# A change to a kernel

A Trainium2 kernel in Tile for eight cores. Each change is traced through the code before it is run; then its result is given, and at the end why.

## The inputs

From the reference program:

~~~python
D_MODEL = 2048
BATCH = 1
SEQ = 256
DEPTH = 2
GRID_W = 64
N_MIXERS = 2
N_SSM_LAYERS = (DEPTH + N_MIXERS - 1) // N_MIXERS
N_NA_LAYERS = DEPTH // N_MIXERS
EXPAND = 2
SSM_D_INNER = EXPAND * D_MODEL
SSM_HEAD_DIM = 64
SSM_HEADS = SSM_D_INNER // SSM_HEAD_DIM
SSM_GROUPS = 8
SSM_STATE = 128
SSM_CONV_W = 7
SSM_CHUNK = 128
SSM_CONV_DIM = SSM_D_INNER + 2 * SSM_GROUPS * SSM_STATE
SSM_IN_DIM = SSM_D_INNER + SSM_CONV_DIM + 2 * SSM_HEADS
NA_D_INNER = EXPAND * D_MODEL
NA_HEAD_DIM = 128
NA_HEADS = NA_D_INNER // NA_HEAD_DIM
NA_WIN_H = 8
NA_WIN_W = 16
NA_IN_DIM = 4 * NA_D_INNER
NORM_EPS = 1e-5
DT_MIN = 1e-3
DT_MAX = 1e-1
kernel_name = "bidir_ssd_natten_hybrid"
_drawn_inputs = setup_float32
def setup_float32(seed: int = 0) -> dict:
    key = jax.random.key(0)
    ks = jax.random.split(key, 16)
    f32 = jnp.float32
    NS, NN = N_SSM_LAYERS, N_NA_LAYERS
    x = jax.random.normal(ks[0], (BATCH, SEQ, D_MODEL), f32)
    norm_w = 1.0 + 0.02 * jax.random.normal(ks[1], (DEPTH, D_MODEL), f32)
    ssm_w_in = jax.random.normal(ks[2], (NS, D_MODEL, SSM_IN_DIM), f32) * D_MODEL ** -0.5
    ssm_conv_w = jax.random.normal(ks[3], (NS, SSM_CONV_W, SSM_CONV_DIM), f32) * SSM_CONV_W ** -0.5
    ssm_conv_b = 0.02 * jax.random.normal(ks[4], (NS, SSM_CONV_DIM), f32)
    dt0 = jnp.exp(jax.random.uniform(ks[5], (NS, 2, SSM_HEADS), f32,
                                     np.log(DT_MIN), np.log(DT_MAX)))
    ssm_dt_bias = dt0 + jnp.log(-jnp.expm1(-dt0))
    ssm_A_log = jnp.log(jax.random.uniform(ks[6], (NS, 2, SSM_HEADS), f32, 1.0, 16.0))
    ssm_D = 1.0 + 0.1 * jax.random.normal(ks[7], (NS, SSM_HEADS), f32)
    ssm_norm_w = 1.0 + 0.02 * jax.random.normal(ks[8], (NS, SSM_D_INNER), f32)
    ssm_w_out = jax.random.normal(ks[9], (NS, SSM_D_INNER, D_MODEL), f32) * SSM_D_INNER ** -0.5
    na_w_in = jax.random.normal(ks[10], (NN, D_MODEL, NA_IN_DIM), f32) * D_MODEL ** -0.5
    na_rpb = 0.1 * jax.random.normal(ks[11], (NN, NA_HEADS, 2 * NA_WIN_H - 1, 2 * NA_WIN_W - 1), f32)
    na_w_out = jax.random.normal(ks[12], (NN, NA_D_INNER, D_MODEL), f32) * NA_D_INNER ** -0.5
    final_norm_w = 1.0 + 0.02 * jax.random.normal(ks[13], (D_MODEL,), f32)
    return {"x": x, "norm_w": norm_w, "ssm_w_in": ssm_w_in, "ssm_conv_w": ssm_conv_w,
            "ssm_conv_b": ssm_conv_b, "ssm_dt_bias": ssm_dt_bias, "ssm_A_log": ssm_A_log,
            "ssm_D": ssm_D, "ssm_norm_w": ssm_norm_w, "ssm_w_out": ssm_w_out,
            "na_w_in": na_w_in, "na_rpb": na_rpb, "na_w_out": na_w_out,
            "final_norm_w": final_norm_w}
def setup_float32(seed=0):
    import zlib
    import numpy as np
    out = dict(_drawn_inputs(seed))
    spreads = {}
    factors = {}
    for name, (base, spread) in spreads.items():
        noise = np.random.default_rng([zlib.crc32(name.encode()), seed]).standard_normal(out[name].shape)
        drawn = base * np.exp(spread * noise) if base else spread * noise
        out[name] = __import__('jax').numpy.asarray(drawn.astype(out[name].dtype))
    for name, factor in factors.items():
        out[name] = (out[name] * factor).astype(out[name].dtype)
    return out
def setup_inputs():
    return {k: jnp.asarray(v).astype(jnp.bfloat16) for k, v in setup_float32(0).items()}
~~~

## The kernel

This version passes the check below. Parts that the changes do not touch are left out, as marked.

~~~python
import numpy as np
import ml_dtypes
from concourse import mybir, bass
F32 = mybir.dt.float32
BF = mybir.dt.bfloat16
ALU = mybir.AluOpType
ACT = mybir.ActivationFunctionType
AX = mybir.AxisListType
EPE, EACT, EDVE = mybir.EngineType.PE, mybir.EngineType.Activation, mybir.EngineType.DVE
GROUPS = [list(range(8))]
RN2 = 2048.0**0.5
SHARD8 = ("core_a", "core_b", "hbm")
def input_shard_spec():
# ... lines 14 to 34 stand in the diff
    nc = tc.nc
    PE, DVE, SC, PL, SP = nc.tensor, nc.vector, nc.scalar, nc.gpsimd, nc.sync
    x = ins["x"][0]
# ... lines 38 to 44 stand in the diff
    t_sel = nc.inline_tensor(sel_np, name="cst_sel")
    with (
        tc.sbuf_pool(name="cst", bufs=1) as cst,
        tc.sbuf_pool(name="wts", bufs=1) as wts,
        tc.sbuf_pool(name="act", bufs=1) as act,
        tc.sbuf_pool(name="wrk", bufs=2) as wrk,
        tc.psum_pool(name="ps", bufs=1) as ps,
        tc.manual_schedule(engines={EPE, EACT, EDVE}),
    ):
        def psum(shape, dt, name, tag="mm"):
            return ps.tile(shape, dt, name=name, tag=tag, bufs=4 if tag == "mm" else 2)
        def wk(shape, dt, name, tag=None, bufs=2):
# ... lines 57 to 86 stand in the diff
        SP.dma_start(out=wC[:], in_=w1[:, :, ds(pid * 128 + 9216, 128)])
        wz = wts.tile([128, 16, 512], BF, name="wz", tag="w", bufs=5)
        for q in range(4):
            SP.dma_start(out=wz[:, 4 * q : 4 * q + 4, :], in_=w1[:, 4 * q : 4 * q + 4, ds(pid * 512, 512)])
        crow = cst.tile([8, 768], BF, name="crow")
        cw = ins["ssm_conv_w"][0]
        cbv = ins["ssm_conv_b"]
        PL.dma_start(out=crow[0:7, 0:512], in_=cw[:, ds(pid * 512, 512)])
        PL.dma_start(
            out=crow[0:7, 512:768].rearrange("p (q c) -> p q c", q=2),
            in_=cw[:, 4096:6144].rearrange("i (q c) -> i q c", q=2)[:, :, ds(pid * 128, 128)],
        )
        PL.dma_start(out=crow[7:8, 0:512], in_=cbv[:, ds(pid * 512, 512)])
        PL.dma_start(
            out=crow[7:8, 512:768].rearrange("p (q c) -> p q c", q=2),
            in_=cbv[:, 4096:6144].rearrange("i (q c) -> i q c", q=2)[:, :, ds(pid * 128, 128)],
        )
        dtbias = cst.tile([128, 2, 8], BF, name="dtbias")
        alog = cst.tile([128, 2, 8], BF, name="alog")
        PL.dma_start(out=dtbias[:], in_=ins["ssm_dt_bias"][0][:, ds(pid * 8, 8)].partition_broadcast(128))
        PL.dma_start(out=alog[:], in_=ins["ssm_A_log"][0][:, ds(pid * 8, 8)].partition_broadcast(128))
# ... lines 108 to 115 stand in the diff
        PL.memset(ones[:], 1.0)
        rows2 = cst.tile([6, 128], BF, name="rows2")
        SC.dma_start(out=rows2[0:2, :], in_=ins["norm_w"][1, ds(pid * 256, 256)].rearrange("(a b) -> a b", b=128))
# ... lines 119 to 126 stand in the diff
        SP.dma_start(out=xres[:], in_=xr[:, :, ds(pid * 256, 256)])
        wo1 = wts.tile([128, 8, 4, 256], BF, name="wo1", tag="w", bufs=5)
        w1o = ins["ssm_w_out"][0].rearrange("(r t p) c -> p r t c", p=128, t=4)
        for r in range(4):
            SP.dma_start(out=wo1[:, 2 * r : 2 * r + 2], in_=w1o[:, 2 * r : 2 * r + 2])
        SC.preload_act_table_set("natural_log_exp_and_others")
        def warm(n, name):
            p = psum([128, 512], F32, f"warm{name}", tag="aux")
            for i in range(n):
                PE.matmul(p[:], wu[:, 0:128], wu[:], start=(i == 0), stop=(i == n - 1))
        warm(8, "a")
        ident32 = cst.tile([128, 128], F32, name="ident32")
        SC.activation(ident32[:], ident, ACT.Copy)
        pads = []
        for idx in range(6):
            pad = act.tile([128, 262], BF, name=f"pad{idx}")
            PL.memset(pad[:, 0:3], 0.0)
            PL.memset(pad[:, 259:262], 0.0)
            pads.append(pad)
        hp = cst.tile([128, 2], F32, name="hp")
        PL.memset(hp[:], -0.5)
        def rs_from_parts(parts, n, name):
            w = parts.shape[1]
            k = int(np.prod(parts.shape[2:]))
            ss = wk([128, w], F32, name + "_ss", bufs=1)
            jk = wk(list(parts.shape), F32, name + "_jk", bufs=1)
            for c in range(w):
                SC.activation(jk[:, c], parts[:, c], ACT.Copy, bias=n * 1e-5 / k, accum_out=ss[:, c : c + 1])
            r = act.tile([128, w], F32, name=name)
            PL.tensor_tensor(r[:], ss[:], hp[:, 0:w], ALU.pow)
            return r
        def bcast(dst, dsth, r, name):
            n = r.shape[1]
            p = psum([128, n * 128], F32, name + "_ps", tag="aux")
            for c in range(n):
                PE.matmul(
                    p[:, c * 128 : (c + 1) * 128],
                    r[:, c : c + 1].to_broadcast([128, 128]),
                    ident32[:],
                    start=True,
# ... lines 167 to 202 stand in the diff
                    PE.matmul(
                        px[t],
                        wx[:, kt, t * 128 : (t + 1) * 128],
                        uT[:, kt, :],
# ... lines 207 to 235 stand in the diff
                PE.matmul(
                    pdt[:, c, :],
                    uT[:, kt, c * 128 : (c + 1) * 128],
                    wdt[:, kt, :, :].rearrange("p a b -> p (a b)"),
# ... lines 240 to 263 stand in the diff
            eng.tensor_tensor(
                rr[c][:, d],
                (triB if d else triF).unsqueeze(1).to_broadcast([128, 8, 128]),
                dtAb[:, c, d * 8 : d * 8 + 8].unsqueeze(2).to_broadcast([128, 8, 128]),
# ... lines 268 to 294 stand in the diff
            for q in range(2):
                p = psum([128, 4, 128], F32, f"pE{c}{q}", tag="aux")
                PE.matmul(p[:], Mf, R[0, c][:, 4 * q : 4 * q + 4, :], start=True, stop=False)
                PE.matmul(p[:], Mb, R[1, c][:, 4 * q : 4 * q + 4, :], start=False, stop=True)
                SC.activation(e[:, 4 * q : 4 * q + 4, :], p[:], ACT.Exp)
            E.append(e)
        pbc = [psum([128, 256], F32, f"pbc{i}") for i in range(2)]
        def bcproj(idx, wt):
            for kt in range(16):
                PE.matmul(pbc[idx][:], wt[:, kt, :], uT[:, kt, :], start=(kt == 0), stop=(kt == 15))
        xs = [act.tile([128, 256], BF, name=f"xs{t}") for t in range(4)]
# ... lines 306 to 327 stand in the diff
                    g[:], pads[idx][:, i : i + 256], ccol[:, idx, i : i + 1], g[:], ALU.mult, ALU.add
                )
        def run(gen, n=99):
# ... lines 331 to 374 stand in the diff
            tk = slice(c * 128, (c + 1) * 128)
            pz[c, tp] = psum([128, 2, 128], F32, f"pz{c}{tp}")
            for kt in range(16):
                for t in (2 * tp, 2 * tp + 1):
                    PE.matmul(
                        pz[c, tp][:, t % 2, :],
                        wz[:, kt, t * 128 : (t + 1) * 128],
                        uT[:, kt, tk],
                        start=(kt == 0 and t % 2 == 0),
                        stop=(kt == 15 and t % 2 == 1),
                    )
        zst = {}
        def zgate(c, tp):
# ... lines 388 to 400 stand in the diff
            p = psum([128, 512], BF, f"pxt{c}", tag="tp")
            for t in range(4):
                PE.transpose(p[:, t * 128 : (t + 1) * 128], xs[t][:, c * 128 : (c + 1) * 128], ident)
            xall = act.tile([128, 4, 8, 64], BF, name=f"xall{c}", tag="r4", bufs=2)
            SC.activation(xall[:, 0].rearrange("p h e -> p (h e)"), p[:], ACT.Copy)
            xt[c] = xall
        def xscale(key, c, eng):
            n, sc = {"f": (1, dt[:, c, 0:8]), "b": (2, dt[:, c, 8:16]), "o": (3, dto[:, c, :])}[key]
            xx = xt[c][:, n]
            eng.tensor_tensor(
                xx, xt[c][:, 0], sc.unsqueeze(2).to_broadcast([128, 8, 64]), ALU.mult
# ... lines 412 to 416 left out
        def cbmat(c):
            p = psum([128, 256], F32, f"pcb{c}", tag="aux")
            PE.matmul(p[:], BT[:, c * 128 : (c + 1) * 128], CT[:], start=True, stop=True)
            m = act.tile([128, 128], BF, name=f"cbX{c}")
            SC.activation(m[:], p[:, (1 - c) * 128 : (2 - c) * 128], ACT.Copy)
            cbx[c] = m
            pcb[c] = p
        def gmat(c, eng):
            for key, tri in (("F", triF), ("B", triB)):
                if key not in eng:
                    continue
                m = wk([128, 128], BF, "cbm", bufs=4)
                DVE.tensor_tensor(m[:], pcb[c][:, c * 128 : (c + 1) * 128], tri, ALU.mult)
                g = act.tile([128, 8, 128], BF, name=f"G{key}{c}", tag="g2", bufs=6)
                eng[key].tensor_tensor(g[:], E[c][:], m[:].unsqueeze(1).to_broadcast([128, 8, 128]), ALU.mult)
                G[key, c] = g
        yo = {}
        def yother(c):
            p = psum([128, 512], F32, f"pyo{c}", tag="tp")
            PE.matmul(p[:], cbx[1 - c][:], xd["o", 1 - c].rearrange("p h e -> p (h e)"), start=True, stop=True)
            o = act.tile([128, 8, 64], BF, name=f"yo{c}")
            DVE.tensor_tensor(
                o[:],
                p[:].rearrange("p (h e) -> p h e", h=8),
                eu[:, 2 + c, :].unsqueeze(2).to_broadcast([128, 8, 64]),
                ALU.mult,
            )
            yo[c] = o
        py = {}
        def ymat(c):
            tk = slice(c * 128, (c + 1) * 128)
            p = psum([128, 4, 128], F32, f"py{c}")
            for t in range(4):
                PE.matmul(p[:, t, :], dgD[:, t, :], xs[t][:, tk], start=(t == 0), stop=False)
            for h in range(8):
                o = p[64 * (h % 2) : 64 * (h % 2) + 64, h // 2, :]
                PE.matmul(o, xd["f", c][:, h, :], G["F", c][:, h, :], start=False, stop=False)
                PE.matmul(o, xd["b", c][:, h, :], G["B", c][:, h, :], start=False, stop=False)
            for t in range(4):
                PE.matmul(
                    p[:, t, :],
                    yo[c][:, 2 * t : 2 * t + 2, :].rearrange("p h e -> p (h e)"),
                    ident,
# ... lines 460 to 463 left out
        Yall = [act.tile([128, 2, 8, 256], BF, name=f"Yall{c}", tag="y8", bufs=2) for c in range(2)]
# ... lines 465 to 469 left out
        def load_w2(i, parts, gate):
            if i not in wq:
                wq[i] = wts.tile([128, 2, 8, 512], BF, name=f"w2_{i}", tag="w", bufs=5)
            w = wq[i]
            for q in parts:
                m, hf = q // 2, q % 2
                if gate is not None:
                    DVE.tensor_copy(w[0:1, m, 4 * hf, 0:1], gate)
                SP.dma_start(
                    out=w[:, m, 4 * hf : 4 * hf + 4, :],
                    in_=w2[:, m, 4 * hf : 4 * hf + 4, ds(pid * 512 + 4096 * i, 512)],
# ... lines 481 to 485 left out
        def proj(i, c, lo=0, hi=16, heads=range(4)):
            key = (i, c, heads[0])
            if key not in pp:
                pp[key] = psum([128, len(heads), 128], F32, f"pq{i}{c}{heads[0]}")
            p = pp[key]
            for n in range(lo, hi):
                m, r = korder[n]
                for j, h in enumerate(heads):
                    PE.matmul(
# ... lines 495 to 502 left out
        with tc.collective(
            replica_groups=GROUPS,
            shared_outs=[y[:, tp] for y in Yall for tp in range(2)] + [t[:] for t in S1all + Hall + S2all],
            sems=10,
        ) as cc:
            def bc(dst, src, k):
                n = cc.remote_dma_broadcast_einops(dst, src, remote_sem=cc.sems[k], repeat="R p f -> S p R f")
# ... lines 510 to 512 left out
            def ysend(c, tp):
                for t in (2 * tp, 2 * tp + 1):
                    DVE.scalar_tensor_tensor(
                        ysb[c][:, t, :], py[c][:, t, :], cols[:, 18 + t : 19 + t], zst[c][:, t, :], ALU.mult, ALU.mult
                    )
                bc(Yall[c][:, tp], ysb[c][:, 2 * tp : 2 * tp + 2, :].rearrange("p t f -> p (t f)"), 2 * c + tp)
            def ysquare(c):
                yg = wk([128, 4, 128], BF, "yg", bufs=1)
                DVE.tensor_tensor(yg[:], py[c][:], zst[c][:], ALU.mult)
                sq = wk([128, 4, 128], BF, "sq", bufs=2)
                SC.activation(sq[:], yg[:], ACT.Square)
                ysq[c] = sq
            def ystat(c):
                pss = psum([128, 1], F32, f"pss{c}", tag="aux")
                for t in range(4):
                    PE.matmul(pss[:], ysq[c][:, t, :], ones[:], start=(t == 0), stop=(t == 3))
# ... lines 529 to 539 stand in the diff
            xscale("b", 1, PL)
            xscale("f", 0, DVE)
# ... lines 542 to 549 stand in the diff
            ysend(0, 0)
            ysend(0, 1)
# ... lines 552 to 558 stand in the diff
            ysend(1, 0)
            ysquare(0)
            ystat(0)
# ... lines 562 to 567 stand in the diff
                    ph[c] = psum([128, 256], F32, f"ph{c}")
                for n in range(lo, hi):
                    tp, r, t = n // 16, n // 2 % 8, n % 2 + n // 16 * 2
                    PE.matmul(
                        ph[c][:],
                        Yall[c][:, tp, r, (t % 2) * 128 : (t % 2 + 1) * 128],
# ... lines 574 to 579 left out
            def hmake(c):
                rs1[c] = rs_from_parts(S1all[c][:].rearrange("p r c -> p c r"), 4096.0, f"rs1{c}")
                hb[c] = wk([128, 256], BF, "hb")
                DVE.scalar_tensor_tensor(hb[c][:], ph[c][:], rs1[c][:], xres[:, c, :], ALU.mult, ALU.add)
            def hsend(c):
                pht = psum([128, 2, 128], BF, f"pht{c}", tag="tp")
                for m in range(2):
                    PE.transpose(pht[:, m, :], hb[c][:, m * 128 : (m + 1) * 128], ident)
                hs = act.tile([128, 256], BF, name=f"hs{c}")
                DVE.tensor_scalar(hs[:, 0:128], pht[:, 0, :], cols[:, 16:17], None, ALU.mult)
                SC.activation(hs[:, 128:256], pht[:, 1, :], ACT.Copy, scale=cols[:, 17:18])
                bc(Hall[c][:], hs[:], 6 + c)
                DVE.scalar_tensor_tensor(hres[:, c, :], ph[c][:], rs1[c][:], xres[:, c, :], ALU.mult, ALU.add)
                s2 = act.tile([128, 1], F32, name=f"s2{c}")
                junk2 = wk([128, 256], BF, "junk2", "jb", 1)
                SC.activation(junk2[:], hres[:, c, :], ACT.Square, accum_out=s2[:])
                bc(S2all[c][:], s2[:], 8 + c)
                return hs
            o1(0, 0, 32)
            ystat(1)
            hmake(0)
            o1(1, 0, 6)
            hs = hsend(0)
            load_w2(2, (1, 2), hs[0:1, 0:1])
            o1(1, 6, 32)
            hmake(1)
            proj(1, 0, 0, 2)
            hs = hsend(1)
# ... lines 608 to 613 stand in the diff
            for r in range(4):
                DVE.tensor_copy(wo2[0:1, 2 * r, 0, 0:1], gate)
                SP.dma_start(out=wo2[:, 2 * r : 2 * r + 2], in_=w2o[:, 2 * r : 2 * r + 2])
        kT = act.tile([128, 4, 2, 128], BF, name="kT", tag="g2", bufs=6)
        vall = act.tile([128, 2, 512], BF, name="vall", tag="g2", bufs=6)
        v = []
# ... lines 620 to 623 left out
        def vproj(c, lo, hi):
            if lo == 0:
                pvs[c] = psum([128, 512], F32, f"pv{c}")
            pv = pvs[c]
            for n in range(lo, hi):
                m, r = korder[n]
                PE.matmul(
                    pv[:], Hall[c][:, r, m * 128 : (m + 1) * 128], wq[2][:, m, r, :], start=(n == 0), stop=(n == 15)
                )
            if hi < 16:
                return
            vt = vall[:, c]
            SC.activation(vt, pv[:], ACT.Copy, scale=r2[c][:])
            v.append(vt)
        def kevac(c):
# ... lines 639 to 690 stand in the diff
        Fall = [
            wts.tile([128, 8, 129], F32, name="Fall0", tag="wbc", bufs=2),
            wts.tile([128, 2, 8, 65], F32, name="Fall1", tag="wbc", bufs=2),
        ]
        qT = {}
        en = {}
        def qevac(c):
            qT[c] = act.tile([128, 4, 128], BF, name=f"qT{c}", tag="g2", bufs=6)
            DVE.tensor_tensor(
                qT[c][:], pp[0, c, 0][:], rs2b[:, c, :].unsqueeze(1).to_broadcast([128, 4, 128]), ALU.mult
            )
        def scores(c, hh):
            p = psum([128, 2, 256], F32, f"pS{c}{hh}", tag="tp")
            for j in range(2):
                h = 2 * hh + j
                PE.matmul(
                    p[:, j, :], qT[c][:, h, :], kT[:, h].rearrange("p c t -> p (c t)"), start=True, stop=True
                )
            s = wk([128, 2, 256], F32, "s", "f2", 3)
            DVE.scalar_tensor_tensor(
# ... lines 711 to 717 stand in the diff
            nm = wk([128, 2], F32, "nm")
            DVE.tensor_reduce(nm[:], s[:], AX.X, ALU.max, negate=True)
            return s, nm
        def exps(sn):
            s, nm = sn
            e = wk([128, 2, 256], BF, "e")
            den = wk([128, 2], F32, "den")
            for j in range(2):
                SC.activation(e[:, j, :], s[:, j, :], ACT.Exp, bias=nm[:, j : j + 1], accum_out=den[:, j : j + 1])
            return e, den
        def normalise(c, hh, ed):
            e, den = ed
            rd = wk([128, 2], F32, "rd")
            DVE.reciprocal(rd[:], den[:])
            n = act.tile([128, 2, 256], BF, name=f"en{c}{hh}", tag="dg", bufs=5)
            for j in range(2):
                DVE.tensor_scalar(n[:, j, :], e[:, j, :], rd[:, j : j + 1], None, ALU.mult)
            en[c, hh] = n
        def gate_z(c, h0, nh):
            zg = wk([128, nh, 128], F32, "zg", "f1", 4)
            DVE.tensor_tensor(
                zg[:], pp[3, c, h0][:], rs2h[:, c, :].unsqueeze(1).to_broadcast([128, nh, 128]), ALU.mult
            )
            zt = wk([128, nh, 128], F32, "zt", "f1", 4)
            SC.activation(zt[:], zg[:], ACT.Tanh)
            return zg, zt
        def gate_z2(c, h0, nh, zgt):
            zg, zt = zgt
            zz = wk([128, nh, 128], F32, "zz", bufs=2)
            DVE.scalar_tensor_tensor(zz[:], zt[:], 1.0, zg[:], ALU.add, ALU.mult)
            return zz
        PT = {}
        def ptrans(c, hh):
            pT = psum([128, 2, 2, 128], BF, f"pPT{c}{hh}", tag="aux")
            for j in range(2):
                for kb in range(2):
                    PE.transpose(pT[:, j, kb, :], en[c, hh][:, j, kb * 128 : (kb + 1) * 128], ident)
            PT[c, hh] = wk([128, 2, 2, 128], BF, "PT", bufs=2)
            SC.activation(PT[c, hh][:], pT[:], ACT.Copy)
        def pvmat(po, c, hh, j0):
            for j in range(2):
                h = 2 * hh + j
                for kb in range(2):
                    PE.matmul(
                        po[:, j0 + j, :],
                        v[kb][:, h * 128 : (h + 1) * 128],
                        PT[c, hh][:, j, kb, :],
                        start=(kb == 0),
                        stop=(kb == 1),
                    )
        fw = cst.tile([128, 256], F32, name="fw")
# ... lines 769 to 791 stand in the diff
        ed0 = exps(scores(0, 0))
        ed1 = exps(scores(0, 1))
        normalise(0, 0, ed0)
        proj(0, 1, 4, 16)
        qevac(1)
        normalise(0, 1, ed1)
# ... lines 798 to 800 left out
        zg = gate_z(0, 0, 2)
        ed0 = exps(scores(1, 0))
        zz0 = gate_z2(0, 0, 2, zg)
# ... lines 804 to 808 left out
        ) as cc:
            def bc2(dst, src, k):
                n = cc.remote_dma_broadcast_einops(dst, src, remote_sem=cc.sems[k], repeat="R p f -> S p R f")
                cc.wait_inc(cc.sems[k], n, acquire=[dst])
            def osend(c, j, po, j0, zz):
                o = act.tile([128, 2, 128], BF, name=f"os{c}{j}")
                DVE.tensor_tensor(o[:], po[:, j0 : j0 + 2, :], zz[:], ALU.mult)
                bc2(Oall[c][:, j], o[:].rearrange("p h t -> p (h t)"), 2 * c + j)
            proj(3, 0, 0, 8, (2, 3))
            po = psum([128, 4, 128], F32, "po0", tag="tp")
# ... lines 819 to 823 left out
            zg = gate_z(0, 2, 2)
            normalise(1, 1, ed1)
            zz0 = gate_z2(0, 2, 2, zg)
# ... lines 827 to 832 left out
            po1 = psum([128, 2, 128], F32, "po1", tag="tp")
# ... lines 834 to 836 left out
            po2 = psum([128, 2, 128], F32, "po2", tag="tp")
# ... lines 838 to 840 left out
            def final_rs(c):
                if c == 0:
                    parts = Fall[0][:, :, 128:129].rearrange("p r c -> p c r")
                    src = Fall[0][:].bitcast(BF)[:, :, 0:256].unsqueeze(2)
                    o = act.tile([128, 8, 1, 256], BF, name="o_sb0", tag="r4", bufs=2)
                else:
                    parts = Fall[1][:, :, :, 64:65].rearrange("p h r c -> p c h r")
                    src = Fall[1][:].bitcast(BF)[:, :, :, 0:128].rearrange("p h r c -> p r h c")
                    o = act.tile([128, 8, 2, 128], BF, name="o_sb1", tag="r4", bufs=2)
                rf = rs_from_parts(parts, 2048.0, f"rf{c}")
                return rf, src, o
            def final_out(c, rf, src, o):
                ov = out[c * 128 : (c + 1) * 128, :]
                for lo, hi, eng in ((0, 2, DVE), (5, 6, SC), (2, 5, DVE), (6, 8, SC)):
# ... lines 855 to 894 left out
~~~

## The check

Each version is built for the chip and then run in the instruction-level simulator with its race detector on. The run must end, and the outputs must be finite and agree with the reference within bounds. A version can fail by a data race, a semaphore race, a deadlock, NaN or inf, wrong values, a read of memory that it has not written, or a refusal by the build. The simulator fills memory that was never written with NaN and refuses most reads of bytes that still belong to an earlier tile. Tile gives a tile its slot at its first write; tiles of one tag take their slots in the order in which the code first writes them, while other ready work may be reordered; a deadlock over slots is found when the kernel is built. The race detector takes semaphore waits and drains, with what follows from them, as order. Queue order serves between TensorE's matmuls and transposes, except in the row-tile case below; on another engine it does not order a compute instruction's write after an earlier compute instruction's read, whatever the distance. It also counts as data races, when nothing orders them, two engines on one PSUM bank and 32-partition quadrant, reads included; two matmuls from different row tiles of one tiling mode into one bank and quadrant; and two Pool instructions in which different Q7 cores both read or both write the same 16 partitions, the cores being counted from each operand's start partition. A wait on an engine's compute instruction covers its earlier compute instructions. Most reads of SBUF or PSUM bytes last written under another tensor's name are refused, padding included.

## Change 1, to the kernel above

~~~diff
--- before.py
+++ after.py
@@ -14,21 +14,19 @@
     return {
         "ssm_w_out": (None, None, SHARD8),
         "na_w_out": (None, None, SHARD8),
+        "na_rpb": (None, SHARD8, None, None),
     }
 def _consts():
     i = np.arange(128)
     k, l = i[:, None], i[None, :]
-    cb = np.zeros((128, 544), np.float32)
+    cb = np.zeros((128, 448), np.float32)
     cb[:, 0:128] = k == l
     cb[:, 128:256] = k <= l
     cb[:, 256:384] = k >= l
     c = np.arange(64)
     cs = np.clip(c - 8, 0, 48)
     ok = (c[None, :] >= cs[:, None]) & (c[None, :] < cs[:, None] + 16)
-    cb[0:64, 384:448] = np.where(ok, 0.0, -1e30)
-    bd = np.arange(124)
-    cb[0:124, 448:527] = bd[:, None] % 31 == 30 + 16 * (bd[:, None] // 31) - np.arange(79)[None, :]
-    cb[0:124, 527:531] = bd[:, None] // 31 == np.arange(4)[None, :]
+    cb[:, 384:448] = np.tile(np.where(ok, 0.0, -1e30), (2, 1))
     sel = (np.arange(512)[None, :] // 64 == np.arange(8)[:, None]).astype(np.float32)
     return cb.astype(ml_dtypes.bfloat16), sel.astype(ml_dtypes.bfloat16)
 def kernel(tc, ins, outs):
@@ -38,7 +36,6 @@
     w1 = ins["ssm_w_in"][0].rearrange("(k p) c -> p k c", p=128)
     w2 = ins["na_w_in"][0].rearrange("(g m p) c -> p m g c", p=128, m=2)
     out = outs[0][0]
-    pid = nc.partition_id()
     ds = bass.ds
     cb_np, sel_np = _consts()
     t_cb = nc.inline_tensor(cb_np, name="cst_bf")
@@ -57,30 +54,34 @@
             return wrk.tile(shape, dt, name=name, tag=tag or name, bufs=bufs)
         wu = cst.tile([128, 512], BF, name="wu")
         DVE.memset(wu[:], 0.0)
+        x_sb = act.tile([128, 2, 2048], BF, name="x_sb", tag="y8", bufs=2)
+        xr = x.rearrange("(c p) d -> p c d", p=128)
+        wx = wts.tile([128, 16, 512], BF, name="wx", tag="w", bufs=5)
+        XP = [(0, 2), (2, 4), (4, 8), (8, 12), (12, 16)]
+        def load_x(q, eng):
+            a, b = XP[q]
+            eng.dma_start(out=x_sb[:, :, a * 128 : b * 128], in_=xr[:, :, a * 128 : b * 128])
+        def load_wx(q):
+            a, b = XP[q]
+            SP.dma_start(out=wx[:, a:b, :], in_=w1[:, a:b, ds(pid * 512 + 4096, 512)])
+        load_x(0, SP)
         idt = cst.tile([128, 128], BF, name="idt")
-        SP.dma_start(out=idt[:], in_=t_cb[:, 0:128])
+        SC.dma_start(out=idt[:], in_=t_cb[:, 0:128])
         ident = idt[:]
         rows = cst.tile([16, 128], BF, name="rows")
         SC.dma_start(out=rows[:], in_=ins["norm_w"][0].rearrange("(a b) -> a b", b=128))
-        x_sb = act.tile([128, 2, 2048], BF, name="x_sb", tag="y8", bufs=2)
-        xr = x.rearrange("(c p) d -> p c d", p=128)
-        wx = wts.tile([128, 16, 512], BF, name="wx", tag="w", bufs=5)
-        def load_x(q):
-            SP.dma_start(out=x_sb[:, :, q * 512 : (q + 1) * 512], in_=xr[:, :, q * 512 : (q + 1) * 512])
-        def load_wx(q):
-            SP.dma_start(
-                out=wx[:, 4 * q : 4 * q + 4, :], in_=w1[:, 4 * q : 4 * q + 4, ds(pid * 512 + 4096, 512)]
-            )
-        for q in range(3):
-            load_x(q)
+        pid = nc.partition_id()
+        load_wx(0)
+        load_x(1, SP)
+        load_wx(1)
+        for q in range(2, 5):
+            load_x(q, SP)
             load_wx(q)
-        load_x(3)
         wdt = wts.tile([128, 16, 2, 8], BF, name="wdt")
         for q in range(2):
             SP.dma_start(out=wdt[:, :, q, :], in_=w1[:, :, ds(pid * 8 + 10240 + 64 * q, 8)])
-        load_wx(3)
-        cbf = cst.tile([128, 416], BF, name="cbf")
-        SP.dma_start(out=cbf[:], in_=t_cb[:, 128:544])
+        cbf = cst.tile([128, 320], BF, name="cbf")
+        SP.dma_start(out=cbf[:], in_=t_cb[:, 128:448])
         wB = wts.tile([128, 16, 128], BF, name="wB", tag="wbc", bufs=2)
         SP.dma_start(out=wB[:], in_=w1[:, :, ds(pid * 128 + 8192, 128)])
         wC = wts.tile([128, 16, 128], BF, name="wC", tag="wbc", bufs=2)
@@ -108,8 +109,6 @@
         triF = cbf[:, 0:128]
         triB = cbf[:, 128:256]
         maskf = cbf[:, 256:320]
-        wm = cbf[0:124, 320:399]
-        bmask = cbf[0:124, 399:403]
         sel = cst.tile([8, 512], BF, name="sel")
         SC.dma_start(out=sel[:], in_=t_sel[:])
         ones = cst.tile([128, 1], BF, name="ones")
@@ -119,8 +118,6 @@
         SC.dma_start(out=rows2[2:6, :], in_=ins["ssm_norm_w"][0, ds(pid * 512, 512)].rearrange("(a b) -> a b", b=128))
         d8 = cst.tile([8, 1], BF, name="d8")
         SC.dma_start(out=d8[:], in_=ins["ssm_D"][0, ds(pid * 8, 8)].rearrange("(a b) -> a b", b=1))
-        rpb = cst.tile([7, 4, 31], BF, name="rpb")
-        PL.dma_start(out=rpb[:], in_=ins["na_rpb"][0, ds(pid * 4, 4), 4:11, :].rearrange("h a c -> a h c"))
         fwb = cst.tile([128, 256], BF, name="fwb")
         PL.dma_start(out=fwb[:], in_=ins["final_norm_w"][ds(pid * 256, 256)].partition_broadcast(128))
         xres = act.tile([128, 2, 256], BF, name="xres")
@@ -167,36 +164,38 @@
                     stop=True,
                 )
             SC.activation(dst, p[:], ACT.Copy)
-            SC.activation(dsth, p[:], ACT.Copy, scale=0.5)
+            if dsth is not None:
+                SC.activation(dsth, p[:], ACT.Copy, scale=0.5)
         cols = cst.tile([128, 22], F32, name="cols")
         ccol = cst.tile([128, 6, 8], F32, name="ccol")
         pt0 = psum([128, 16], BF, "pt_rows0", tag="aux")
         PE.transpose(pt0[:], rows[:], ident[0:16, 0:16])
         DVE.tensor_scalar(cols[:, 0:16], pt0[:], RN2, None, ALU.mult)
         uT = act.tile([128, 16, 256], BF, name="uT", tag="u8", bufs=1)
-        ss0p = wk([128, 2, 4], F32, "ss0p", bufs=1)
+        ss0p = wk([128, 2, 5], F32, "ss0p", bufs=1)
         def xtrans(q):
-            pq = psum([128, 4, 256], BF, f"pxT{q}", tag="tp")
-            for j in range(4):
+            a, b = XP[q]
+            pq = psum([128, b - a, 256], BF, f"pxT{q}", tag="tp")
+            for kt in range(a, b):
                 for c in range(2):
-                    kt = 4 * q + j
                     PE.transpose(
-                        pq[:, j, c * 128 : (c + 1) * 128], x_sb[:, c, kt * 128 : (kt + 1) * 128], ident
+                        pq[:, kt - a, c * 128 : (c + 1) * 128], x_sb[:, c, kt * 128 : (kt + 1) * 128], ident
                     )
-            for j in range(4):
-                kt = 4 * q + j
-                DVE.tensor_scalar(uT[:, kt, :], pq[:, j, :], cols[:, kt : kt + 1], None, ALU.mult)
+            for kt in range(a, b):
+                DVE.tensor_scalar(uT[:, kt, :], pq[:, kt - a, :], cols[:, kt : kt + 1], None, ALU.mult)
             if q < 2:
                 warm(2, f"b{q}")
             for c in range(2):
                 junk = wk([128, 512], BF, "junk", "jb", 1)
                 SC.activation(
-                    junk[:], x_sb[:, c, q * 512 : (q + 1) * 512], ACT.Square, accum_out=ss0p[:, c, q : q + 1]
+                    junk[:, 0 : (b - a) * 128],
+                    x_sb[:, c, a * 128 : b * 128],
+                    ACT.Square,
+                    accum_out=ss0p[:, c, q : q + 1],
                 )
         pxs = [psum([128, 2, 256], F32, f"px{t}") for t in range(2)]
         px = [pxs[t // 2][:, t % 2, :] for t in range(4)]
         rs0b = act.tile([128, 256], F32, name="rs0b")
-        rs0h = act.tile([128, 256], F32, name="rs0h")
         def xproj(lo, hi):
             for kt in range(lo, hi):
                 for t in range(4):
@@ -207,29 +206,56 @@
                         start=(kt == 0 and t % 2 == 0),
                         stop=(kt == 15 and t % 2 == 1),
                     )
+        diags = {}
+        def diag(idx, eng):
+            dg = act.tile([128, 7, 128], BF, name=f"dg{idx}", tag="dg", bufs=5)
+            if eng is PL:
+                PL.tensor_tensor(
+                    dg[:],
+                    ident.unsqueeze(1).to_broadcast([128, 7, 128]),
+                    ccol[:, idx, 0:7].unsqueeze(2).to_broadcast([128, 7, 128]),
+                    ALU.mult,
+                )
+            else:
+                for i in range(7):
+                    DVE.tensor_scalar(dg[:, i, :], ident, ccol[:, idx, i : i + 1], None, ALU.mult)
+            diags[idx] = dg
+        def make_pad(idx, p):
+            DVE.tensor_tensor(pads[idx][:, 3:259], p, rs0b[:], ALU.mult)
         xtrans(0)
         xtrans(1)
         xproj(0, 4)
+        xtrans(2)
         pt = psum([128, 6, 8], BF, "pt_crow", tag="aux")
         for i in range(6):
             PE.transpose(pt[:, i, :], crow[:, i * 128 : (i + 1) * 128], ident[0:8, 0:8])
-        DVE.tensor_scalar(ccol[:], pt[:], 0.5, None, ALU.mult)
-        diags = {}
-        def diag(idx):
-            dg = act.tile([128, 7, 128], BF, name=f"dg{idx}", tag="dg", bufs=5)
-            for i in range(7):
-                DVE.tensor_scalar(dg[:, i, :], ident, ccol[:, idx, i : i + 1], None, ALU.mult)
-            diags[idx] = dg
-        xtrans(2)
-        diag(0)
+        DVE.tensor_copy(ccol[:], pt[:])
+        diag(4, PL)
+        diag(5, PL)
         xproj(4, 8)
+        diag(0, DVE)
         xtrans(3)
-        diag(1)
+        pD = psum([128, 4], F32, "pD", tag="aux")
+        for t in range(4):
+            PE.matmul(pD[:, t : t + 1], sel[:, t * 128 : (t + 1) * 128], d8[:], start=True, stop=True)
+        pt2 = psum([128, 6], BF, "pt_rows2", tag="aux")
+        PE.transpose(pt2[:], rows2[:], ident[0:6, 0:6])
+        xproj(8, 10)
+        Dc = act.tile([128, 4], F32, name="Dc")
+        DVE.tensor_copy(Dc[:], pD[:])
+        DVE.tensor_scalar(cols[:, 16:18], pt2[:, 0:2], RN2, None, ALU.mult)
+        DVE.tensor_scalar(cols[:, 18:22], pt2[:, 2:6], 64.0, None, ALU.mult)
+        xtrans(4)
         rs0 = rs_from_parts(ss0p[:], 2048.0, "rs0")
-        xproj(8, 12)
-        diag(2)
-        diag(4)
-        diag(5)
+        xproj(10, 14)
+        diag(1, DVE)
+        dgD = act.tile([128, 4, 128], BF, name="dgD")
+        for t in range(4):
+            DVE.tensor_scalar(dgD[:, t, :], ident, Dc[:, t : t + 1], None, ALU.mult)
+        Mfb = cst.tile([128, 2, 128], BF, name="Mfb")
+        DVE.tensor_scalar(Mfb[:].rearrange("p a b -> p (a b)"), cbf[:, 0:256], -1.0, 1.0, ALU.mult, ALU.add)
+        Mf, Mb = Mfb[:, 0], Mfb[:, 1]
+        bcast(rs0b[:], None, rs0, "rs0b")
         pdt = psum([128, 2, 16], F32, "pdt", tag="aux")
         for c in range(2):
             for kt in range(16):
@@ -240,24 +266,25 @@
                     start=(kt == 0),
                     stop=(kt == 15),
                 )
+        xproj(14, 16)
         raw = wk([128, 2, 16], F32, "raw", bufs=1)
         for c in range(2):
             DVE.scalar_tensor_tensor(
                 raw[:, c, :], pdt[:, c, :], rs0[:, c : c + 1], dtbias[:].rearrange("p a b -> p (a b)"), ALU.mult, ALU.add
             )
+        Ae = wk([128, 16], F32, "Ae", bufs=1)
+        SC.activation(Ae[:], alog[:].rearrange("p a b -> p (a b)"), ACT.Exp)
         ab = wk([128, 2, 16], F32, "ab", bufs=1)
         SC.activation(ab[:], raw[:], ACT.Abs)
         SC.activation(ab[:], ab[:], ACT.Exp, scale=-1.0)
         SC.activation(ab[:], ab[:], ACT.Ln, bias=1.0)
-        Ae = wk([128, 16], F32, "Ae", bufs=1)
-        SC.activation(Ae[:], alog[:].rearrange("p a b -> p (a b)"), ACT.Exp)
+        for idx in (0, 1):
+            make_pad(idx, px[idx])
         dt = act.tile([128, 2, 16], F32, name="dt")
         DVE.scalar_tensor_tensor(dt[:], raw[:], 0.0, ab[:], ALU.max, ALU.add)
         dtAb = act.tile([128, 2, 16], BF, name="dtAb")
         for c in range(2):
             DVE.scalar_tensor_tensor(dtAb[:, c, :], dt[:, c, :], -1.0, Ae[:], ALU.mult, ALU.mult)
-        bcast(rs0b[:], rs0h[:], rs0, "rs0b")
-        xproj(12, 16)
         R = {}
         rr = [act.tile([128, 2, 8, 128], BF, name=f"R{c}", tag="r4", bufs=2) for c in range(2)]
         def rmat(d, c, eng):
@@ -268,27 +295,6 @@
                 ALU.mult,
             )
             R[d, c] = rr[c][:, d]
-        def make_pad(idx, p):
-            DVE.tensor_tensor(pads[idx][:, 3:259], p, rs0b[:], ALU.mult)
-        for c in range(2):
-            rmat(1, c, PL)
-        rmat(0, 0, DVE)
-        make_pad(0, px[0])
-        make_pad(3, px[3])
-        make_pad(1, px[1])
-        Mfb = cst.tile([128, 2, 128], BF, name="Mfb")
-        DVE.tensor_scalar(Mfb[:].rearrange("p a b -> p (a b)"), cbf[:, 0:256], -1.0, 1.0, ALU.mult, ALU.add)
-        Mf, Mb = Mfb[:, 0], Mfb[:, 1]
-        pu = psum([128, 4, 8], F32, "pu", tag="aux")
-        PE.matmul(pu[:, 0, :], Mf, dtAb[:, 0, 0:8], start=True, stop=True)
-        PE.matmul(pu[:, 1, :], Mb, dtAb[:, 1, 8:16], start=True, stop=True)
-        PE.matmul(pu[:, 2, :], triB, dtAb[:, 0, 8:16], start=True, stop=True)
-        PE.matmul(pu[:, 3, :], triF, dtAb[:, 1, 0:8], start=True, stop=True)
-        eu = act.tile([128, 4, 8], F32, name="eu")
-        SC.activation(eu[:], pu[:], ACT.Exp)
-        dto = act.tile([128, 2, 8], F32, name="dto")
-        DVE.tensor_tensor(dto[:, 0, :], eu[:, 0, :], dt[:, 0, 0:8], ALU.mult)
-        DVE.tensor_tensor(dto[:, 1, :], eu[:, 1, :], dt[:, 1, 8:16], ALU.mult)
         E = []
         def decay(c):
             e = act.tile([128, 8, 128], BF, name=f"E{c}", tag="g2", bufs=6)
@@ -306,22 +312,18 @@
         bcT = [act.tile([128, 256], BF, name=f"bcT{t}") for t in range(2)]
         gx = {}
         def conv_pe(idx):
-            bias = ccol[:, idx, 7:8]
-            th = wk([128, 256], F32, "cth", "f1", 4)
-            g = wk([128, 256], F32, "cg", "f1", 4)
             pc = psum([128, 256], F32, f"pc{idx}", tag="tp")
             for i in range(7):
                 PE.matmul(pc[:], diags[idx][:, i, :], pads[idx][:, i : i + 256], start=(i == 0), stop=(i == 6))
-            SC.activation(th[:], pc[:], ACT.Tanh, bias=bias)
-            SC.activation(g[:], pc[:], ACT.Identity, bias=bias)
-            gx[idx] = (th, g)
+            gx[idx] = pc
         def silu(res, idx):
-            th, g = gx[idx]
-            DVE.scalar_tensor_tensor(res, th[:], 1.0, g[:], ALU.add, ALU.mult)
+            if idx in diags:
+                SC.activation(res, gx[idx][:], ACT.Silu, bias=ccol[:, idx, 7:8])
+            else:
+                SC.activation(res, gx[idx][:], ACT.Silu)
         def conv_taps(idx, eng):
-            th = wk([128, 256], F32, "cth2", bufs=1)
-            g = wk([128, 256], F32, "cg2", bufs=1)
-            gx[idx] = (th, g)
+            g = wk([128, 256], F32, "cg2", bufs=2)
+            gx[idx] = g
             yield eng.tensor_scalar(g[:], pads[idx][:, 0:256], ccol[:, idx, 0:1], ccol[:, idx, 7:8], ALU.mult, ALU.add)
             for i in range(1, 7):
                 yield eng.scalar_tensor_tensor(
@@ -331,44 +333,37 @@
             for _ in range(n):
                 if next(gen, None) is None:
                     break
-        def tanh_of(idx):
-            SC.activation(gx[idx][0][:], gx[idx][1][:], ACT.Tanh)
+        for c in range(2):
+            rmat(1, c, PL)
+        conv_pe(0)
+        conv_pe(1)
+        rmat(0, 0, DVE)
+        bcproj(0, wB)
+        make_pad(3, px[3])
+        make_pad(2, px[2])
+        decay(0)
+        rmat(0, 1, DVE)
         c3 = conv_taps(3, DVE)
-        run(c3, 3)
-        bcproj(0, wB)
-        conv_pe(0)
+        run(c3, 4)
         make_pad(4, pbc[0][:])
-        run(c3, 3)
-        make_pad(2, px[2])
+        bcproj(1, wC)
+        decay(1)
+        pu = psum([128, 4, 8], F32, "pu", tag="aux")
+        PE.matmul(pu[:, 0, :], Mf, dtAb[:, 0, 0:8], start=True, stop=True)
+        PE.matmul(pu[:, 1, :], Mb, dtAb[:, 1, 8:16], start=True, stop=True)
+        PE.matmul(pu[:, 2, :], triB, dtAb[:, 0, 8:16], start=True, stop=True)
+        PE.matmul(pu[:, 3, :], triF, dtAb[:, 1, 0:8], start=True, stop=True)
+        eu = act.tile([128, 4, 8], F32, name="eu")
+        SC.activation(eu[:], pu[:], ACT.Exp)
+        silu(xs[0][:], 0)
+        silu(xs[1][:], 1)
         run(c3)
-        bcproj(1, wC)
-        conv_pe(1)
-        silu(xs[0][:], 0)
-        conv_pe(4)
+        silu(xs[3][:], 3)
         make_pad(5, pbc[1][:])
-        rmat(0, 1, DVE)
-        silu(xs[1][:], 1)
-        conv_pe(2)
-        silu(bcT[0][:], 4)
-        conv_pe(5)
-        silu(xs[2][:], 2)
-        decay(0)
-        silu(bcT[1][:], 5)
-        tanh_of(3)
-        decay(1)
-        silu(xs[3][:], 3)
-        pD = psum([128, 4], F32, "pD", tag="aux")
-        for t in range(4):
-            PE.matmul(pD[:, t : t + 1], sel[:, t * 128 : (t + 1) * 128], d8[:], start=True, stop=True)
-        pt2 = psum([128, 6], BF, "pt_rows2", tag="aux")
-        PE.transpose(pt2[:], rows2[:], ident[0:6, 0:6])
-        Dc = act.tile([128, 4], F32, name="Dc")
-        DVE.tensor_copy(Dc[:], pD[:])
-        DVE.tensor_scalar(cols[:, 16:18], pt2[:, 0:2], RN2, None, ALU.mult)
-        DVE.tensor_scalar(cols[:, 18:22], pt2[:, 2:6], 64.0, None, ALU.mult)
-        dgD = act.tile([128, 4, 128], BF, name="dgD")
-        for t in range(4):
-            DVE.tensor_scalar(dgD[:, t, :], ident, Dc[:, t : t + 1], None, ALU.mult)
+        dto = act.tile([128, 2, 8], F32, name="dto")
+        DVE.tensor_tensor(dto[:, 0, :], eu[:, 0, :], dt[:, 0, 0:8], ALU.mult)
+        DVE.tensor_tensor(dto[:, 1, :], eu[:, 1, :], dt[:, 1, 8:16], ALU.mult)
+        run(conv_taps(2, DVE))
         BT, CT = bcT
         pz = {}
         def zproj(c, tp):
@@ -388,13 +383,11 @@
             tk = slice(c * 128, (c + 1) * 128)
             zg = wk([128, 2, 128], F32, "zg", "f1", 4)
             DVE.tensor_tensor(
-                zg[:], pz[c, tp][:], rs0h[:, tk].unsqueeze(1).to_broadcast([128, 2, 128]), ALU.mult
+                zg[:], pz[c, tp][:], rs0b[:, tk].unsqueeze(1).to_broadcast([128, 2, 128]), ALU.mult
             )
-            zt = wk([128, 2, 128], F32, "zt", "f1", 4)
-            SC.activation(zt[:], zg[:], ACT.Tanh)
             if tp == 0:
                 zst[c] = wk([128, 4, 128], F32, "zs", "f2", 3)
-            DVE.scalar_tensor_tensor(zst[c][:, 2 * tp : 2 * tp + 2, :], zt[:], 1.0, zg[:], ALU.add, ALU.mult)
+            SC.activation(zst[c][:, 2 * tp : 2 * tp + 2, :], zg[:], ACT.Silu)
         xd = {}
         xt = {}
         def xtok(c):
@@ -529,11 +522,18 @@
                 s1 = act.tile([128, 1], F32, name=f"s1{c}")
                 DVE.tensor_copy(s1[:], pss[:])
                 bc(S1all[c][:], s1[:], 4 + c)
+            zproj(0, 0)
+            conv_pe(4)
+            conv_pe(5)
+            silu(bcT[0][:], 4)
+            silu(bcT[1][:], 5)
+            silu(xs[2][:], 2)
+            zproj(0, 1)
+            zgate(0, 0)
             xtok(0)
             xtok(1)
             cbmat(0)
             cbmat(1)
-            zproj(0, 0)
             xscale("o", 1, PL)
             xscale("o", 0, PL)
             xscale("f", 1, PL)
@@ -542,8 +542,7 @@
             xscale("b", 0, DVE)
             gmat(0, {"F": DVE, "B": DVE})
             yother(0)
-            zproj(0, 1)
-            zgate(0, 0)
+            zproj(1, 0)
             gmat(1, {"B": PL})
             zgate(0, 1)
             ymat(0)
@@ -552,7 +551,6 @@
             load_w2(2, (0,), ysb[0][0:1, 3, 0:1])
             yother(1)
             gmat(1, {"F": DVE})
-            zproj(1, 0)
             zgate(1, 0)
             ymat(1)
             zproj(1, 1)
@@ -562,6 +560,8 @@
             zgate(1, 1)
             ysend(1, 1)
             ysquare(1)
+            SC.preload_act_table_set("exp_and_others")
+            Ub = act.tile([128, 4, 6, 64], BF, name="Ub", tag="u8", bufs=1)
             ph = {}
             def o1(c, lo, hi):
                 if c not in ph:
@@ -608,6 +608,13 @@
             gate = hs[0:1, 0:1]
             load_w2(2, (3,), gate)
             load_w2(0, range(4), gate)
+            for half in range(2):
+                for h in range(4):
+                    src = ins["na_rpb"][0, h, 5 - half : 11 - half, 15:31]
+                    SP.dma_start(
+                        out=Ub[64 * half : 64 * half + 64, h].rearrange("p i c -> i p c"),
+                        in_=bass.AP(src.tensor, src.offset, [[31, 6], [-1, 64], [1, 64]]),
+                    )
             load_w2(3, range(4), gate)
             wo2 = wts.tile([128, 8, 4, 256], BF, name="wo2", tag="w", bufs=5)
             w2o = ins["na_w_out"][0].rearrange("(r t p) c -> p r t c", p=128, t=4)
@@ -639,52 +646,9 @@
             DVE.tensor_tensor(
                 kT[:, :, c, :], pp[1, c, 0][:], rs2b[:, c, :].unsqueeze(1).to_broadcast([128, 4, 128]), ALU.mult
             )
-        Ub = act.tile([128, 4, 2, 4, 64], BF, name="Ub", tag="u8", bufs=1)
-        rpbD = cst.tile([124, 4, 28], BF, name="rpbD")
-        rpb4 = cst.tile([7, 4, 4, 31], BF, name="rpb4")
-        DVE.tensor_copy(rpb4[:], rpb[:].unsqueeze(2).to_broadcast([7, 4, 4, 31]))
-        def bias_table():
-            prp = psum([124, 28], F32, "prp", tag="aux")
-            for h in range(4):
-                PE.matmul(
-                    prp[:, 7 * h : 7 * h + 7],
-                    rpb4[:, h].rearrange("p b d -> p (b d)"),
-                    ident[0:7, 0:7],
-                    start=True,
-                    stop=True,
-                )
-            DVE.tensor_tensor(
-                rpbD[:],
-                prp[:].unsqueeze(1).to_broadcast([124, 4, 28]),
-                bmask.unsqueeze(2).to_broadcast([124, 4, 28]),
-                ALU.mult,
-            )
-        def bias_block(gq):
-            pb = psum([64, 4, 4, 28], F32, f"pb{gq}", tag="aux")
-            for g in range(4):
-                o = 15 - (4 * gq + g)
-                PE.matmul(
-                    pb[:, g],
-                    wm[:, o : o + 64],
-                    rpbD[:].rearrange("p b c -> p (b c)"),
-                    start=True,
-                    stop=True,
-                )
-            pbv = pb[:].rearrange("p g b (h d) -> p h d b g", h=4)
-            for half in range(2):
-                sl = slice(64 * half, 64 * half + 64)
-                for t in range(2):
-                    d0 = 3 - (2 * t + half)
-                    for h in range(4):
-                        DVE.tensor_tensor(
-                            Ub[sl, h, t].rearrange("p i (b g) -> p i b g", b=4)[:, :, :, 4 * gq : 4 * gq + 4],
-                            pbv[:, h, d0 : d0 + 4],
-                            maskf[0:64, :]
-                            .rearrange("p (b g) -> p b g", b=4)[:, :, 4 * gq : 4 * gq + 4]
-                            .unsqueeze(1)
-                            .to_broadcast([64, 4, 4, 4]),
-                            ALU.add,
-                        )
+        def bias_mask():
+            u = Ub[:].rearrange("p h i c -> p (h i) c")
+            DVE.tensor_tensor(u, u, maskf.unsqueeze(1).to_broadcast([128, 24, 64]), ALU.add)
         Oall = [
             act.tile([128, 2, 8, 256], BF, name=f"Oall{c}", tag="y8", bufs=2) for c in range(2)
         ]
@@ -711,7 +675,7 @@
                 s[:],
                 p[:],
                 128.0**-0.5,
-                Ub[:, 2 * hh : 2 * hh + 2, c].rearrange("p h i c -> p h (i c)"),
+                Ub[:, 2 * hh : 2 * hh + 2, 2 - 2 * c : 6 - 2 * c].rearrange("p h i c -> p h (i c)"),
                 ALU.mult,
                 ALU.add,
             )
@@ -769,23 +733,19 @@
         stat2(0)
         PL.tensor_scalar(fw[:], fwb[:], RN2, None, ALU.mult)
         proj(1, 0, 2, 16)
-        bias_table()
         bcast(rs2b[:, 0, :], rs2h[:, 0, :], r2[0], "rs2b0")
         kevac(0)
         vproj(0, 0, 4)
-        bias_block(0)
         vproj(0, 4, 12)
-        bias_block(1)
         vproj(0, 12, 16)
         stat2(1)
         proj(1, 1, 0, 4)
-        bias_block(2)
         proj(1, 1, 4, 12)
-        bias_block(3)
         proj(1, 1, 12, 16)
         vproj(1, 0, 16)
         bcast(rs2b[:, 1, :], rs2h[:, 1, :], r2[1], "rs2b1")
         kevac(1)
+        bias_mask()
         proj(0, 0)
         qevac(0)
         proj(0, 1, 0, 4)
~~~

### Trace

1. The diff, in its order.
   - Shard spec and constants: `na_rpb` is sharded by head; `cb` shrinks from 544 to 448 columns; the mask now covers 128 rows.
   - `pid` is taken later. The `x_sb`/`wx` loads follow `XP`. `cbf` becomes [128,320]. `wm`, `bmask` and `rpb` go.
   - `bcast` gets an optional half output, `rs0h` goes, `ss0p` becomes [128,2,5], and `xtrans` has five parts (tag `tp`).
   - `diag` moves partly to Pool (tag `dg`). `pD`, `pt2`, `Dc`, `dgD` and `Mfb` move earlier (tag `aux`). `xproj` is split anew.
   - Convolution: Silu replaces Tanh, channel 2 uses taps, `cg2` has two buffers, and `conv_pe`, `decay` and `pu` are reordered.
   - `zgate` uses Silu. `zproj(0,0)`, `zproj(0,1)` and `zproj(1,0)` move (tag `mm`). A table preload is added.
   - `Ub` becomes [128,4,6,64] (tag `u8`), filled by eight DMAs. `bias_mask` replaces `bias_table` and `bias_block`, and `scores` gets a new slice.

2. Constants. `cbf` is `t_cb[:, 128:448]`, 320 columns. `triF` is 0:128, `triB` 128:256, and `maskf` 256:320, which is `cb[:, 384:448]`. The tiled mask is 128 by 64. All widths agree. The definition of `pid` precedes `load_wx(0)`, its first use; `load_x(0, SP)` does not need it.

3. Input pieces. `XP` is (0,2),(2,4),(4,8),(8,12),(12,16). `xtrans(0)` and `xtrans(1)` write `uT` 0..3, then `xproj(0, 4)` reads 0..3. `xtrans(2)` writes 4..7 before `xproj(4, 8)`, and `xtrans(3)` writes 8..11 before `xproj(8, 10)`. `xtrans(4)` writes 12..15 before `xproj(10, 14)`, `pdt` and `xproj(14, 16)`. Start remains at kt 0 and stop at kt 15. The largest `pq` is 4*256*2 = 2048 bytes, one bank. In `ss0p`, five columns per c are written by q = 0..4; `rs_from_parts` takes k = 5 and adds 5*(n*1e-5/5), the same epsilon. `junk` is written 256 or 512 wide and is never read.

4. Does the `aux` rotation of two close on itself? First writes run warm a, `pt_rows0`, warm b0, warm b1, `pt_crow`, `pD`, `pt2`, `rs0b_ps`, `pdt`, four `pE`, `pu`, `pcb0`, `pcb1`. `pt2` needs `pt_crow` freed by `DVE.tensor_copy(ccol[:], pt[:])` at the latest, which stands before it. `rs0b_ps` needs `pD` read by `Dc`, also earlier on VectorE. `pdt` needs the two `cols` writes. `pE00` needs the `bcast` copy on ScalarE. Each release waits only on earlier TensorE work, so no cycle forms.

5. Pool `diag(4, PL)`: inputs `ident` (SBUF, BF) and `ccol` (SBUF, F32), output SBUF, no PSUM. `ccol` was written just before by VectorE, and every operand starts at partition 0, so each core keeps its own 16 partitions. Tag `dg` takes diags 4, 5, 0, 1, then `en00` in the fifth slot; `en01` and later ones reuse diags whose last `conv_pe` is long past.

6. Does Silu reproduce the old scaling? Before, `ccol` was halved and the result was g(1+tanh g) with g half the input, which is Silu of the full input. Now `ccol` is whole. Channels 0, 1, 4, 5 are in `diags` and take `bias=ccol[:, idx, 7:8]`; 2 and 3 carry the bias in tap 0 (`ccol[:, idx, 7:8]` as addend) and call Silu with none. In `zgate`, `rs0b` replaces the half-scale `rs0h`, again whole. Values agree. On tables, the Trainium skill's ScalarE page says the back end puts a load before an activation that needs one, so the preload only moves cost.

7. Tag `tp`, two slots: `pxT0..4`, `pc0`, `pc1`, `pc4`, `pc5`, `pxt0`. `pc0` and `pc1` stay held until `silu(xs[0][:], 0)` and `silu(xs[1][:], 1)`, which on ScalarE follow `decay(0)`, `decay(1)` and `eu`. Does TensorE need `tp` before those are fed? Between `conv_pe(1)` and `conv_pe(4)` it runs `bcproj(0)`, `decay(0)`, `bcproj(1)`, `decay(1)`, `pu` and `zproj(0,0)`: only `aux` and `mm`. The `decay(1)` operand `rmat(0, 1, DVE)` stands ahead of it. The chain runs forward.

8. Tag `mm`, four slots: `pxs0`, `pxs1`, `pbc0`, `pbc1`, `pz00`, `pz01`, `pz10`, `py0`, `py1`, `pz11`, `ph0`. `pz00` needs `make_pad` 0 and 1, `pz01` needs 2 and 3, `pz10` needs `make_pad(4, ...)`, `py0` needs `make_pad(5, ...)`. All are earlier on VectorE. `py1` needs `zgate(0, 0)`; `pz11` needs `zgate(0, 1)`, ahead of `ymat(0)`; `ph0` needs `zgate(1, 0)`, ahead of `ymat(1)`. No cycle.

9. Taps: `make_pad(3, ...)` and `make_pad(2, ...)` precede their `conv_taps`. `run(c3, 4)` takes four of seven steps and `run(c3)` the rest before `silu(xs[3][:], 3)`. `cg2` with two buffers holds channels 3 and 2 apart. `silu(xs[2][:], 2)` and both `bcT` precede `xtok` and `cbmat`.

10. `Ub` source. The offset is h*465 + (5-half)*31 + 15 and the index adds 31*i - p + c. Lowest, h=0, half=1, i=0, p=63, c=0: 139-63 = 76. Highest, h=3, half=0, i=5, p=0, c=63: 1565+155+63 = 1783, under 4*465 = 1860. No read leaves the tensor. Indices beyond a row's 31 columns fetch other finite entries; the window mask covers those pairs with -1e30.

11. `Ub` indexing. The old table used row 4 + 3 - (2c+half) + i = 7-2c-half+i. The new slot j holds row 5-half+j, and `2 - 2 * c : 6 - 2 * c` gives j = 2-2c+i, hence 7-2c-half+i. The column is 15-p+c, as required. For c=0 slots 2..5, for c=1 slots 0..3; all six are loaded for each of four heads and both halves. With 32 heads over eight cores, local h 0..3 equals the former `pid * 4` slice.

12. Is the DMA destination legal? `Ub[64 * half : 64 * half + 64, h].rearrange("p i c -> i p c")` puts the partition second. The Trainium skill's DMA page warns that an SBUF-side pattern whose non-leading dim steps partitions builds but mis-addresses on the chip, because dim 0 alone gives the partition. By the flat reading of the pattern the 6*64*64 destinations are right and distinct. If the lowering keeps this order and the simulator follows the chip, part of `Ub` stays unwritten and `bias_mask` reads NaN or foreign bytes. Whether the builder brings the partition to the front, or which reading the simulator takes, is on no printed line. This stays open as the one real hazard.

13. `bias_mask` adds `maskf` broadcast over 24 rows into exactly the same `Ub` bytes, after the DMAs and before `scores`. Tag `u8` has one slot: `uT` is last read in `zproj(1,1)`, ahead of the DMAs in code, so the slot comes free; 3072 bytes fit the 8192. The DMAs stand behind gated weight loads, and nothing they wait for depends on them.

14. Weighing. Dependencies, slots, scales and the bias geometry all close. The riskiest new access is the `Ub` DMA of step 12. Under flat addressing, steps 10 and 11 with `2 - 2 * c : 6 - 2 * c` close it; under the chip's addressing it would fail as an unwritten read or wrong values. The page says such a pattern builds, so a refusal is less likely. The forecast is a pass, with that access as the main reservation.

Verdict before the run: it passes the check (chance of passing: 64 in 100).

### Result

The version was refused by the build.

~~~text
ValueError: I-1047: neuron-cc cannot compile the DMA traced at kernel.py:704. Its destination access pattern on Ub_905 is [[64, 6], [1536, 64], [1, 64]] ([step, count] in elements, after Bass reshaped it to match the other side), starting at element 0. Dim 0 has a step of 64, but dim 0 on SB visits partitions, which are 1536 elements apart in this tensor. To stay inside one partition, make that partition dim 0 with a count of 1 and put the steps in later dims, for example tile[p : p + 1, :].rearrange("o (a b) -> o a b", b=...). To visit several partitions, step a multiple of 1536 elements, or issue one DMA for each step of dim 0.
~~~

## Trying a fix

Step 12 found the place: the `"p i c -> i p c"` view of `Ub_905` puts `i` first. The message's `[[64, 6], [1536, 64], [1, 64]]` is that order: step 64 for `i`, while partitions are 1536 elements apart (4*6*64) and stand second. Both sides must lead with `p`.

~~~diff
--- before.py
+++ after.py
@@ -613,6 +613,6 @@
                     src = ins["na_rpb"][0, h, 5 - half : 11 - half, 15:31]
                     SP.dma_start(
-                        out=Ub[64 * half : 64 * half + 64, h].rearrange("p i c -> i p c"),
-                        in_=bass.AP(src.tensor, src.offset, [[31, 6], [-1, 64], [1, 64]]),
+                        out=Ub[64 * half : 64 * half + 64, h],
+                        in_=bass.AP(src.tensor, src.offset, [[-1, 64], [31, 6], [1, 64]]),
                     )
             load_w2(3, range(4), gate)
~~~

The destination now leads with 64 partitions at step 1536, then 6 by 64 elements inside each; the source takes the same order, so every (p, i, c) still receives the same element, between indices 76 and 1783 of 1860. New risk: the source now leads with step -1, which the build might refuse, and the refusal may have hidden a later fault in the new order or in Silu. Slots and counts are unchanged, so a pass is more likely. Chance of passing: 77 in 100.

The patched version was refused by the build.

~~~text
ValueError: I-1047: neuron-cc cannot compile the DMA traced at kernel.py:614. Its source access pattern on na_rpb is [[-1, 64], [31, 6], [1, 64]] ([step, count] in elements, after Bass reshaped it to match the other side), starting at element 170. Dim 0 has a step of -1, and only a later dim may step backwards through DRAM. Issue one DMA for each step of dim 0, or copy in forward order and reorder afterwards (a matmul with a flipped identity reverses the partitions of finite values).
~~~

### A second try, on top of the first

The run shows that the first fault is gone: the message now names the source on `na_rpb`, so the destination order is accepted. The second one came with the first patch. Change 1 needs the table value at start minus `p` plus `c`, and the first patch put `p` first, so dim 0 of `[[-1, 64], [31, 6], [1, 64]]` steps by -1, which only a later dim may do. SBUF wants `p` in dim 0, so the two rules together exclude the reversed copy. The repair can load the partitions forward and reverse them on chip. A start 63 lower with step 1 puts the row of `p` in partition 63-p of its half. A constant with a one where `(k ^ 63) == l` reverses each 64-row half in one matmul per head; the mask is then added from PSUM. This keeps eight DMAs, where one per partition would take many.

~~~diff
--- before.py
+++ after.py
@@ -20,5 +20,5 @@
     i = np.arange(128)
     k, l = i[:, None], i[None, :]
-    cb = np.zeros((128, 448), np.float32)
+    cb = np.zeros((128, 576), np.float32)
     cb[:, 0:128] = k == l
     cb[:, 128:256] = k <= l
@@ -28,4 +28,5 @@
     ok = (c[None, :] >= cs[:, None]) & (c[None, :] < cs[:, None] + 16)
     cb[:, 384:448] = np.tile(np.where(ok, 0.0, -1e30), (2, 1))
+    cb[:, 448:576] = (k ^ 63) == l
     sel = (np.arange(512)[None, :] // 64 == np.arange(8)[:, None]).astype(np.float32)
     return cb.astype(ml_dtypes.bfloat16), sel.astype(ml_dtypes.bfloat16)
@@ -81,6 +82,6 @@
         for q in range(2):
             SP.dma_start(out=wdt[:, :, q, :], in_=w1[:, :, ds(pid * 8 + 10240 + 64 * q, 8)])
-        cbf = cst.tile([128, 320], BF, name="cbf")
-        SP.dma_start(out=cbf[:], in_=t_cb[:, 128:448])
+        cbf = cst.tile([128, 448], BF, name="cbf")
+        SP.dma_start(out=cbf[:], in_=t_cb[:, 128:576])
         wB = wts.tile([128, 16, 128], BF, name="wB", tag="wbc", bufs=2)
         SP.dma_start(out=wB[:], in_=w1[:, :, ds(pid * 128 + 8192, 128)])
@@ -110,4 +111,5 @@
         triB = cbf[:, 128:256]
         maskf = cbf[:, 256:320]
+        flip = cbf[:, 320:448]
         sel = cst.tile([8, 512], BF, name="sel")
         SC.dma_start(out=sel[:], in_=t_sel[:])
@@ -614,5 +616,5 @@
                     SP.dma_start(
                         out=Ub[64 * half : 64 * half + 64, h],
-                        in_=bass.AP(src.tensor, src.offset, [[-1, 64], [31, 6], [1, 64]]),
+                        in_=bass.AP(src.tensor, src.offset - 63, [[1, 64], [31, 6], [1, 64]]),
                     )
             load_w2(3, range(4), gate)
@@ -648,6 +650,8 @@
             )
         def bias_mask():
-            u = Ub[:].rearrange("p h i c -> p (h i) c")
-            DVE.tensor_tensor(u, u, maskf.unsqueeze(1).to_broadcast([128, 24, 64]), ALU.add)
+            for h in range(4):
+                p = psum([128, 6, 64], F32, f"pub{h}", tag="aux")
+                PE.matmul(p[:], flip, Ub[:, h], start=True, stop=True)
+                DVE.tensor_tensor(Ub[:, h], p[:], maskf.unsqueeze(1).to_broadcast([128, 6, 64]), ALU.add)
         Oall = [
             act.tile([128, 2, 8, 256], BF, name=f"Oall{c}", tag="y8", bufs=2) for c in range(2)
~~~

All steps of both patterns are now positive, partitions lead, and the elements read are still 76 to 1783. The flip copies finite bf16 values exactly. `cbf` grows by 256 bytes per partition. Remaining risks are SBUF space and a later fault of change 1 that no build has reached; both look smaller than the chance of a pass. Chance of passing: 79 in 100.

The patched version passed the check.

The last run confirms that the patched version builds and passes, flip and forward load together; it was not run on a chip. The patch cures the fault. It gives up the plain copy with one masking add: TensorE gains four matmuls before `proj(0, 0)`, and four adds read PSUM. "Exclude the reversed copy" holds only for one direct DMA per head and half: the message itself offers "one DMA for each step of dim 0".

## Why change 1 failed

Two rules decide the case, both stated by the build's messages. On the SBUF side of a DMA, dim 0 visits partitions, so its step must be a whole number of partition rows. In DRAM, only a later dim may step backwards. The reversed window has `p` as the partition and as the backward index at once, so either order breaks one of them.

Before the change neither rule was touched. `rpb` was loaded forward with its table row leading on both sides, and the reversal lay in the constant `wm`, which `bias_block` applied by matmul.

The Trainium skill's DMA page likewise says the DGE takes the partition from dim 0 only. It says such patterns mostly build and that neuron-cc rejects only the plain transposed form; the build rejected this one.

On a chip. The build refuses this version, so no program exists and nothing reaches a chip.

The trace in hindsight. Step 12 reached the right line but left it open. It saw that the destination "puts the partition second"; step 14 then held that "a refusal is less likely" because the page "says such a pattern builds". That page also says neuron-cc rejects the plain transposed form, and this destination, with two dims swapped, invites that test. Step 14 also let "Under flat addressing" carry the pass, a reading that the cited page contradicts.

The second fault was not yet one in the traced version, where the backward step stood in dim 1. Step 10 had the term `- p` in hand, but used it for bounds only; asking which dim carries it once the partition leads would have put the question to the first repair.

Step 4 says each `aux` release waits only on earlier TensorE work. The `raw` reads that free `pdt` also wait for `rs0` from Pool and `dtbias` from a DMA; both are earlier in code, so its finding is unaffected. The bounds of step 10 and the row arithmetic of step 11 recount correctly, and the patched version keeps both.

To carry over. When a DMA's SBUF side is rearranged to match a hand-built source, write out the [step, count] lists of both sides and check that dim 0 steps whole partitions in SBUF and does not step backwards in DRAM. If one order cannot meet both, expect a refusal: load forward and do the reversal separately, for example by a matmul with a flipped identity, or issue one DMA for each step of dim 0.
